# Retention, gated convolution and product-key expert layer for prompt and sample tokens

A Trainium2 kernel in raw Bass, and a series of changes to it. Each change is traced through the code, then its result is given.

The kernel runs one layer over eight tiles of 128 prompt tokens and one tile of 32 sample tokens, with the tiles in four groups; its stages are projections, retention with a gate, a gated convolution, an output projection onto the residual, and a product-key choice of experts whose outputs are summed. The sync, scalar, tensor and vector engines each hold a list of Python generators, and `advance` emits their instructions at numbered slots, on all but sync among the expert steps `g`. PE writes PSUM tensors such as `tp`, `mm`, `x1_ps` and `expert_sum`; the scalar and vector engines empty them into SBUF buffers that several stages share, such as `qkvg`, `x1` and `conv_out`. Slots fix the order within one engine only. Between engines the order comes from semaphores whose wait values are computed from the slots by functions such as `scores_before` and `turns_before`.

## The inputs

The reference program's inputs, by name, type and shape:

~~~text
x_prompt: float32 [1, 1024, 1024]
x_sample: float32 [1, 32, 1024]
state_ret: float32 [1, 1, 4, 128, 128]
state_conv: float32 [1, 1, 2, 512]
norm_mix_g: float32 [1, 1024]
w_in: float32 [1, 1024, 3584]
conv_w: float32 [1, 3, 512]
w_out: float32 [1, 1024, 1024]
norm_ffn_g: float32 [1, 1024]
peer_wq: float32 [1, 1024, 2048]
peer_keys1: float32 [1, 8, 128, 128]
peer_keys2: float32 [1, 8, 128, 128]
peer_u: float32 [1, 16384, 1024]
peer_v: float32 [1, 16384, 1024]
norm_final_g: float32 [1024]
~~~

## The kernel

This version passes the check below. Parts that the changes do not touch are left out, as marked.

~~~python
from contextlib import ExitStack
import concourse.bass as bass
from concourse import mybir
F32 = mybir.dt.float32
I32 = mybir.dt.int32
U32 = mybir.dt.uint32
ALU = mybir.AluOpType
ACT = mybir.ActivationFunctionType
AX_X = mybir.AxisListType.X
P = 128
D = 1024
KC = D // P
SEQ = 1024
DEC = 32
TOK = SEQ + DEC
TILES = SEQ // P
SAMPLE = TILES
H = 4
RET = H * P
CH = (D - RET) // P
PH = 8
BLK = 2 * PH
NK = 128
TOPK = 16
STEPS = PH * TOPK
QUADS = P // DEC
TOTAL = TILES * STEPS + STEPS // QUADS
RING = 7
BUFFERS = 3
UNIT = 256
RET_UNITS = 4 * RET // UNIT
CONV_UNITS = 3 * CH
EPS = 1e-6
LOWEST = -3.0e38
GROUPS = [(0, 1), (2, 3), (4, 5), (6, 7, SAMPLE)]
ORDERS = [(0, 1), (2, 3), (4, 5), (SAMPLE, 6, 7)]
RANK = {t: r for r, t in enumerate(t for order in ORDERS for t in order)}
FIRST = -2 * STEPS
LAST = TOTAL + 16
USE_AT = [24, 64, 24, 24]
USE_EVERY = 4
MIX_EVERY = 22
QUADS_AT = 7 * STEPS + 40
def rows_of(t):
    return P if t < SAMPLE else DEC
def group_of(t):
    return min(t // 2, len(GROUPS) - 1)
def base_of(j):
    return 2 * STEPS * (j - 1)
def width(j):
    return sum(rows_of(t) for t in GROUPS[j])
def column(t):
    return P * (t - GROUPS[group_of(t)][0])
def place(t):
    return ORDERS[group_of(t)].index(t)
def first_use_at(j):
    return base_of(j) + USE_AT[j]
def conv_at(j):
    return first_use_at(j) + USE_EVERY * RET_UNITS * (1 if j == 0 else len(GROUPS[j]))
def mix_at(t):
    j = group_of(t)
    if t == 1:
        return 4
    return conv_at(j) + (24 if j in (1, 2) else 4) + MIX_EVERY * place(t)
def out_at(t):
    j = group_of(t)
    return max(mix_at(t) + 22, conv_at(j) + USE_EVERY * CONV_UNITS + 2 + 10 * place(t))
def x_turn_at(t):
    if t < 2:
        return first_use_at(0) - 4 + 16 * t
    return first_use_at(group_of(t)) - 10 + 4 * place(t)
def residual_stays(t):
    return t < 2 or t in (2, 4)
TURNS = [(x_turn_at(t), t, "x") for t in RANK]
TURNS += [(out_at(0) + 10, 0, "first"), (mix_at(1) + 23, 0, "xn"), (out_at(1) + 13, 1, "xn")]
for j in range(1, len(GROUPS)):
    TURNS += [(out_at(ORDERS[j][-1]) + 12 + 3 * place(t), t, "xn") for t in ORDERS[j]]
TURNS.sort()
def x_turn(t):
    return [x[1:] for x in TURNS].index((t, "x"))
def last_turn_at(j):
    return max(x[0] for x in TURNS if group_of(x[1]) == j and x[2] == "xn")
PASSES = [(0, 0, (0,), -130, 4, 0), (0, 1, (0,), -106, 4, 0), (0, 2, (0,), 12, 3, 1), (0, 3, (0,), 22, 2, 1)]
PASSES += [(0, h, (0, 1), 43 + 14 * (h - 4), 3, 0) for h in range(4, PH)]
PASSES += [(0, h, (1,), 96 + 7 * h, 3, 0) for h in range(4)]
for j in range(1, len(GROUPS)):
    PASSES += [(j, h, GROUPS[j], last_turn_at(j) + 5 + 15 * h, 2, 0) for h in range(PH)]
SCORES = [(h, t) for _, h, tiles, *_ in PASSES for t in tiles]
CHOICES = [c for c in SCORES if c[1] != SAMPLE] + [c for c in SCORES if c[1] == SAMPLE]
def score(h, t):
    return SCORES.index((h, t))
def pick(h, t):
    return CHOICES.index((h, t))
def pass_of(h, t):
    return [n for n, p in enumerate(PASSES) if p[1] == h and t in p[2]][0]
def pass_end(n):
    return PASSES[n][3] + -(-2 * KC // PASSES[n][4])
def copy_at(n):
    return pass_end(n) + (PASSES[n][4] == 2)
def keys_at(h, t):
    n = pass_of(h, t)
    return copy_at(n) + 1 + (3 if t == SAMPLE else 7 * PASSES[n][2].index(t))
def scores_at(h, t):
    return keys_at(h, t) + (1 if PASSES[pass_of(h, t)][4] > 2 else 2)
def choose_at(h, t):
    if (h, t) == (1, 0):
        return 0
    return choose_at(PH - 1, t - 1) + 7 * (h + 1) if t == SAMPLE else scores_at(h, t) + 1
def passes_before(slot):
    return sum(p[3] < slot for p in PASSES)
def copies_before(slot):
    return sum(1 + (n == 0 or width(p[0]) > 2 * P) for n, p in enumerate(PASSES) if p[3] < slot)
def copied(n):
    return copies_before(PASSES[n][3] + 1)
def scores_before(slot):
    return sum(keys_at(h, t) < slot for h, t in SCORES)
def turns_before(slot):
    return sum(x[0] < slot for x in TURNS)
# ... lines 119 to 130 left out
USES = [uses_of(j) for j in range(len(GROUPS))]
USES_BEFORE = [sum(len(u) for u in USES[:j]) for j in range(len(GROUPS) + 1)]
def use_at(j, kind, unit, t=None):
    return [x[:3] for x in USES[j]].index((kind, unit, t))
# ... lines 135 to 141 left out
def taken(j, q):
    flat = [x[0] for u in USES[:j] for x in u] + [x[0] for x in USES[j][:q + 1]]
    by_act = flat[-1] in ("ret", "C")
    return "act" if by_act else "dve", sum((k in ("ret", "C")) == by_act for k in flat)
# ... lines 146 to 149 left out
STREAM = sorted(
# ... lines 151 to 154 left out
ITEM = {x[2:]: i for i, x in enumerate(STREAM)}
# ... lines 156 to 165 left out
GATES = sorted(((t, first, last) for t in range(TILES + 1) for first, last in batches_of(t)),
# ... lines 167 to 169 left out
def layer_kernel(nc, xT, x, w_ret, w_conv, w_out, wq, keysT, uv, g_mix, g_ffn, g_fin, conv_par,
                 ret_state, cos_sin, decay_p, decay_s, edge_p, edge_s, block_decay, ident, sel, iota,
                 y, out_ret_p, out_ret_s, out_conv_p, out_conv_s):
    with ExitStack() as ctx:
        def sb(name, shape, dt=F32):
            return ctx.enter_context(nc.sbuf_tensor(name, shape, dt))
        def sem(name):
            return ctx.enter_context(nc.semaphore(name))
# ... lines 178 to 237 left out
        def qk_of(t):
            return qkvg[:, t % 2, 0:2 * RET] if t < SAMPLE else x1[:, 0, :]
        def vg_of(t):
            return qkvg[:, t % 2, 2 * RET:] if t < SAMPLE else xn[:, 0, :]
        def k_dec_of(t):
# ... lines 243 to 245 left out
        def gatedT_of(t):
            return vg_of(t)[:, RET:].rearrange("p (h c) -> p h c", h=H)
        def x1_of(t):
            return x1[:, t % 2, :] if t < SAMPLE else xn_in[:, 0:D]
        def xn_of(t):
            return xn[:, t % 3, :] if t < SAMPLE else xn_in[:, D:2 * D]
        def scores_of(t, h):
            if t < SAMPLE:
                return scores[:, :, :]
            return qkvg[:, 0, h * 2 * NK:(h + 1) * 2 * NK].rearrange("p (s k) -> p s k", s=2)
        def cs_of(t):
            return state_s[:, 0:2, :] if t == 1 else cs_sb[:, :, :]
        def x_hat_of(t):
            return qk_of(t)
        def x_of(t):
            return x1[:, t % 2, :] if residual_stays(t) else qk_of(t)
        def state_of(t):
            return state_p if t < SAMPLE else state_s
        expert_sum = ctx.enter_context(nc.psum_tensor("expert_sum", [P, D], F32))
        x1_ps = ctx.enter_context(nc.psum_tensor("x1_ps", [P, D], F32))
        tp = ctx.enter_context(nc.psum_tensor("tp", [P, 2, 512], F32))
        mm = ctx.enter_context(nc.psum_tensor("mm", [P, 2, 512], F32))
        def bank_of(j, q):
            b = bank_index(j, q)
            return expert_sum[:, (b - 1) * 512:b * 512] if b else mm[:, 1, :]
        def pass_width(n):
            return sum(rows_of(t) for t in PASSES[n][2])
# ... lines 273 to 297 left out
        last_table = sem("last_table")
        x_ahead_in = [sem("x_ahead_in0"), sem("x_ahead_in1"), sem("x_ahead_in2")]
        ret_in = [sem(f"ret_in{u}") for u in range(RING)]
        stream_in = [sem(f"stream_in{b}") for b in range(BUFFERS)]
        x_in = [sem("x_in0"), sem("x_in1"), sem("x_in2")]
        cs_in, cs_second_in = sem("cs_in"), sem("cs_second_in")
        state_in = sem("state_in")
        state_out = sem("state_out")
        tails_ready, tails_out = sem("tails_ready"), sem("tails_out")
        x_squared, x_scaled = sem("x_squared"), sem("x_scaled")
        projected, act_took, dve_took = sem("projected"), sem("act_took"), sem("dve_took")
        TAKEN = dict(act=act_took, dve=dve_took)
        silu_done, rotated, qkT_ready, qkT_copied = (sem("silu_done"), sem("rotated"), sem("qkT_ready"),
                                                     sem("qkT_copied"))
        scores_ready, decayed_ready, ret_ready = sem("scores_ready"), sem("decayed_ready"), sem("ret_ready")
        ret_squared, ret_rooted, gated = sem("ret_squared"), sem("ret_rooted"), sem("gated")
        tanh_done = sem("tanh_done")
        gatedT_ready, gatedT_copied = sem("gatedT_ready"), sem("gatedT_copied")
        wout_done, x1_ready, x1_squared, xn_ready = (sem("wout_done"), sem("x1_ready"), sem("x1_squared"),
                                                     sem("xn_ready"))
        xnT_ready, xnT_copied = sem("xnT_ready"), sem("xnT_copied")
        queried, query_copied, keyed, keyed_copied = (sem("queried"), sem("query_copied"), sem("keyed"),
                                                      sem("keyed_copied"))
        scores_read, exp_in, exp_done, chosen, gate_ready = (sem("scores_read"), sem("exp_in"), sem("exp_done"),
                                                             sem("chosen"), sem("gate_ready"))
        quads_idx, quads_gate, quads_xn = sem("quads_idx"), sem("quads_gate"), sem("quads_xn")
# ... lines 324 to 331 left out
        CONSTS = [
            (edge_p_sb[:, :, :], edge_p), (decay_p_sb[:, :, :], decay_p), (iota_sb[:, :], iota),
            (edge_s_sb[:, :, :], edge_s), (decay_s_sb[:, :, :], decay_s),
        ]
        def wait(eng, s, value):
            if value > 0:
                eng.wait_ge(s, value)
        def advance(programs, slot):
            for p in programs:
                while p[1] <= slot:
                    p[1] = next(p[0], LAST + 1)
        def started(*generators):
            return [[g, FIRST - 1] for g in generators]
        def bc(ap, axis, n):
            ap = ap.unsqueeze(axis)
            shape = list(ap.shape)
            shape[axis] = n
            return ap.broadcast_to(shape)
        def x_loaded(eng, t):
            if residual_stays(t):
                eng.wait_ge(x_in[t % 2], 16 * (t // 2 + 1))
            elif t == SAMPLE:
                eng.wait_ge(x_ahead_in[2], 16)
            else:
                eng.wait_ge(x_ahead_in[t % 2], 16 * (t // 2) if t % 2 else 16)
        def y_stored(eng, t):
            eng.wait_ge(y_out[t % 3], 16 * (t // 3 + 1))
        def tile_of(g):
            return g // STEPS, g % STEPS
        def end_of(t):
# ... lines 362 to 368 left out
        def _(sp):
            def load_first():
                yield FIRST
                sp.dma_start(x1[:, 0, :], x[0:P, :]).then_inc(x_in[0], 16)
                for u in range(RING):
                    sp.dma_start(ring[:, u, :], w_ret[u]).then_inc(ret_in[u], 16)
                    if u == 1:
                        sp.dma_start(x1[:, 1, :], x[P:2 * P, :]).then_inc(x_in[1], 16)
                    if u == 3:
                        sp.dma_start(cs_sb[:, :, :], cos_sin[0:P, :, :]).then_inc(cs_in, 16)
# ... lines 379 to 381 left out
            def load_x_ahead(t):
                n, j = rows_of(t), group_of(t)
                yield first_use_at(j) - 22
                if residual_stays(t):
                    sp.wait_ge(sum_started, t - 1)
                    sp.dma_start(x1_of(t), x[t * P:(t + 1) * P, :]).then_inc(x_in[0], 16)
                    return
                sp.wait_ge(x1_ready, GROUPS[j][0])
                if t == SAMPLE:
                    sp.wait_ge(sum_started, 5)
                sp.dma_start(x_of(t)[0:n, :], x[t * P:t * P + n, :]).then_inc(x_ahead_in[2 if t == SAMPLE else t % 2], 16)
            def used(i):
                kind, j, n = STREAM[i][2:]
# ... lines 395 to 422 left out
                sp.dma_start(keys_sb[:, :, :], keysT).then_inc(keys_in, 16)
                sp.dma_start(cs_of(1), cos_sin[P:2 * P, :, :]).then_inc(cs_second_in, 16)
                sp.dma_start(g_fin_sb[:, :], g_fin).then_inc(g_fin_in, 16)
                yield base_of(1) + STEPS
                sp.wait_ge(rotated, 2)
                sp.dma_start(state_s[:, :, :], ret_state).then_inc(state_in, 16)
            def load_x(t):
                n, j = rows_of(t), group_of(t)
                rows = slice(t * P, t * P + n)
                if residual_stays(t):
                    return
                if t == SAMPLE:
                    yield conv_at(j) + USE_EVERY * CONV_UNITS
                    sp.wait_ge(projected, USES_BEFORE[j + 1])
                elif t == 6:
                    yield mix_at(SAMPLE) + 20
                    sp.wait_ge(gated, RANK[SAMPLE] + 1)
                    sp.wait_ge(sum_started, t - 1)
                else:
                    yield base_of(j) + (STEPS + 2 if t % 2 else 12)
                    sp.wait_ge(sum_started, t - 1)
                sp.dma_start(x1_of(t)[0:n, :], x[rows, :]).then_inc(x_in[2 if t == SAMPLE else t % 2], 16)
            def load_cs(t):
                if t < 2:
                    return
                n, r = rows_of(t), place(t)
                yield mix_at(t) - (16 if r else 10)
                sp.wait_ge(rotated, RANK[t])
                sp.dma_start(cs_sb[0:n, :, :], cos_sin[t * P:t * P + n, :, :]).then_inc(cs_in, 16)
            def store_y(t):
# ... lines 453 to 456 left out
            def store_states():
# ... lines 458 to 462 left out
                yield mix_at(7) + 20
                sp.wait_ge(gated, TILES + 1)
                sp.dma_start(out_ret_p, state_p[:, :, :]).then_inc(state_out, 16)
                sp.dma_start(out_ret_s, state_s[:, :, :]).then_inc(state_out, 16)
# ... lines 467 to 495 left out
        def _(act):
# ... lines 497 to 500 left out
            def norm(t):
                n, r = rows_of(t), RANK[t]
                yield x_turn_at(t) - 3
                x_loaded(act, t)
                wait(act, x1_ready, GROUPS[group_of(t)][0])
                if t == SAMPLE:
                    y_stored(act, 3)
                if r == 0:
                    act.wait_ge(root_table, 1)
                else:
                    act.wait_ge(x_scaled, 2 * r)
                act.activation(vg_of(t)[0:n, :], x_of(t)[0:n, :], ACT.Square,
                               accum_out=stat[0:n, 8:9]).then_inc(x_squared, 1)
                act.wait_ge(x_squared, 2 * r + 1)
                act.activation(stat[0:n, 8:9], stat[0:n, 8:9], ACT.Sqrt, bias=eps_sb[0:n, :],
                               scale=1.0 / D).then_inc(x_squared, 1)
            def projection(j):
                for q, (kind, unit, t, slot) in enumerate(USES[j]):
                    if kind not in ("ret", "C"):
                        continue
                    yield slot if slot in range(4) else slot + 4
                    act.wait_ge(projected, USES_BEFORE[j] + q + 1)
                    bank = bank_of(j, q)
                    if kind == "C":
                        if unit:
                            act.wait_ge(dve_took, taken(j, q - 1)[1])
                        act.activation(gate_c[:, 0:width(j)], bank[:, 0:width(j)], ACT.Copy).then_inc(act_took, 1)
                        continue
                    n, at = rows_of(t), (unit % 4) * UNIT
                    if unit in (0, 4):
                        wait(act, x1_ready, GROUPS[j][0])
                        if t == SAMPLE:
                            act.wait_ge(sum_started, 5)
                            y_stored(act, 3)
                    dst = qk_of(t) if unit < 4 else vg_of(t)
                    act.activation(dst[0:n, at:at + UNIT], bank[0:n, 0:UNIT], ACT.Copy).then_inc(act_took, 1)
            def retention(t):
                n, r, j = rows_of(t), RANK[t], group_of(t)
                at = mix_at(t)
                yield at
                act.wait_ge(act_took, taken(j, use_at(j, "ret", RET_UNITS - 1, t))[1])
                if scores_before(at):
                    act.wait_ge(first_keyed, 2)
                    wait(act, keyed, scores_before(at) - 1)
                act.activation(qT[0:n, :], vg_of(t)[0:n, RET:], ACT.Tanh, scale=0.5).then_inc(tanh_done, 1)
                yield at + 5
                for i in range(2):
                    act.wait_ge(qkT_ready, 2 * r + i + 1)
                    act.activation(qkT[:, i * H:(i + 1) * H, 0:n],
                                   tp[:, i, :].rearrange("p (h c) -> p h c", h=H)[:, :, 0:n],
                                   ACT.Copy).then_inc(qkT_copied, 1)
                yield at + 16
                act.wait_ge(ret_squared, r + 1)
                act.activation(stat[0:n, 0:H], stat[0:n, 0:H], ACT.Sqrt, bias=eps_sb[0:n, :],
                               scale=1.0 / P).then_inc(ret_rooted, 1)
                yield at + 20
                act.wait_ge(gatedT_ready, r + 1)
                act.activation(gatedT_of(t)[:, :, 0:n], mm[:, 0, :].rearrange("p (h c) -> p h c", h=H)[:, :, 0:n],
                               ACT.Copy).then_inc(gatedT_copied, 1)
            def out(t):
                n, r, j = rows_of(t), RANK[t], group_of(t)
                at = out_at(t)
                yield at + 10
                if r == 0:
                    half = D // 2
                    act.wait_ge(x1_half, 1)
                    act.activation(xn_of(t)[:, 0:half], x1_of(t)[:, 0:half], ACT.Square,
                                   accum_out=stat[:, 6:7]).then_inc(first_squared, 1)
                    act.wait_ge(first_squared, 1)
                    act.activation(stat[:, 7:8], stat[:, 6:7], ACT.Identity, bias=eps_sb[:, :],
                                   scale=1.0 / D).then_inc(first_squared, 1)
                    act.wait_ge(x1_ready, 1)
                    act.activation(xn_of(t)[:, half:], x1_of(t)[:, half:], ACT.Square,
                                   accum_out=stat[:, 4:5]).then_inc(x1_squared, 1)
                    act.wait_ge(x1_squared, 1)
                    act.wait_ge(first_squared, 2)
                    act.activation(stat[:, 4:5], stat[:, 4:5], ACT.Sqrt, bias=stat[:, 7:8],
                                   scale=1.0 / D).then_inc(x1_squared, 1)
                    return
                act.wait_ge(x1_ready, r + 1)
                if 3 <= t < SAMPLE:
                    y_stored(act, t - 3)
                act.activation(xn_of(t)[0:n, :], x1_of(t)[0:n, :], ACT.Square,
                               accum_out=stat[0:n, 4:5]).then_inc(x1_squared, 1)
                act.wait_ge(x1_squared, 2 * r + 1)
                act.activation(stat[0:n, 4:5], stat[0:n, 4:5], ACT.Sqrt, bias=eps_sb[0:n, :],
                               scale=1.0 / D).then_inc(x1_squared, 1)
            def turn_round(c):
                slot, t, of = TURNS[c]
                n = rows_of(t)
                if of == "x":
                    return
                if of == "xn":
                    dst = xnT_of_group(group_of(t))[:, :, column(t):column(t) + n]
                else:
                    dst = xnT_of_first()
                for i in range(2):
                    yield slot + 2 + i
                    act.wait_ge(xnT_ready, 2 * c + i + 1)
                    act.activation(dst[:, i * 4:(i + 1) * 4, :],
                                   tp[:, i, :].rearrange("p (h c) -> p h c", h=4)[:, :, 0:n],
                                   ACT.Copy).then_inc(xnT_copied, 1)
            def queries():
                for m, (j, h, tiles, *_) in enumerate(PASSES):
                    yield copy_at(m)
                    act.wait_ge(silu_done, sum(mix_at(t) < copy_at(m) for t in RANK))
                    w = pass_width(m)
                    if m == 0:
                        for s in range(2):
                            act.wait_ge(queried, s + 1)
                            act.activation(queryT(m, s), query_bank(m, s), ACT.Copy).then_inc(query_copied, 1)
                        continue
                    act.wait_ge(queried, 2 * (m + 1))
                    act.wait_ge(first_keyed, 2)
                    wait(act, keyed, score(h, tiles[0]) - 1)
                    if w <= 2 * P:
                        act.activation(qT[:, :].rearrange("p (s c) -> p s c", s=2)[:, :, 0:w],
                                       mm[:, PASSES[m][5], :].rearrange("p (s c) -> p s c", s=2)[:, :, 0:w],
                                       ACT.Copy).then_inc(query_copied, 1)
                    else:
                        for s in range(2):
                            act.activation(queryT(m, s), query_bank(m, s), ACT.Copy).then_inc(query_copied, 1)
            def score_copies():
                for c, (h, t) in enumerate(SCORES):
                    if c == 0:
                        continue
                    n = rows_of(t)
                    yield scores_at(h, t)
                    act.wait_ge(keyed, c)
                    if t < SAMPLE:
                        wait(act, scores_read, pick(h, t) - 1)
                    act.activation(scores_of(t, h)[0:n, :, :], tp[0:n, c % 2, 0:2 * NK].rearrange("p (s k) -> p s k", s=2),
                                   ACT.Copy).then_inc(keyed_copied, 1)
            def exponentials():
                for t, first, last in GATES:
                    n = rows_of(t)
                    yield choose_at(last, t) + 6
                    act.wait_ge(exp_in, pick(last, t) + 1)
                    g = gate[0:n, t % 4, first * TOPK:(last + 1) * TOPK]
                    act.activation(g, g, ACT.Exp).then_inc(exp_done, 1)
            def quads():
                yield QUADS_AT
                y_stored(act, 5)
                act.wait_ge(xn_ready, RANK[SAMPLE] + 1)
                for q in range(QUADS):
                    act.activation(xn[q * DEC:(q + 1) * DEC, 2, :], xn_of(SAMPLE)[0:DEC, :],
                                   ACT.Copy).then_inc(quads_xn, 1)
            def finish(t):
                n = rows_of(t)
                yield end_of(t)
                if t == SAMPLE:
# ... lines 652 to 658 left out
                    act.activation(stat[0:n, 6:7], stat[0:n, 6:7], ACT.Sqrt, bias=eps_sb[0:n, :],
                                   scale=1.0 / D).then_inc(sum_squared, 1)
                    return
                act.wait_ge(slot_free, end_of(t))
                act.activation(sum_T[t][:, :, :], expert_sum[:, :].rearrange("p (k t) -> p k t", k=KC),
                               ACT.Copy).then_inc(sum_copied, 1)
                yield end_of(t) + 3
                act.wait_ge(sum_back, t + 1)
                act.activation(xn[0:n, t % 3, :], x1_ps[0:n, :], ACT.Square,
                               accum_out=stat[0:n, 6:7]).then_inc(sum_squared, 1)
                act.wait_ge(sum_squared, 2 * t + 1)
                act.activation(stat[0:n, 6:7], stat[0:n, 6:7], ACT.Sqrt, bias=eps_sb[0:n, :],
                               scale=1.0 / D).then_inc(sum_squared, 1)
            programs = started(*[finish(t) for t in range(TILES + 1)],
                               *[norm(t) for t in RANK], *[projection(j) for j in range(4)],
                               *[stage(t) for t in RANK for stage in (retention, out)],
                               *[turn_round(c) for c in range(len(TURNS))],
                               queries(), score_copies(), exponentials(), quads())
            for slot in range(FIRST, 0):
                advance(programs, slot)
            for g in range(TOTAL):
                act.wait_ge(dotted, g + 1)
                d = dots[:, g % RING:g % RING + 1]
                act.activation(d, d, ACT.Gelu_apprx_tanh).then_inc(gelu_done, 1)
                t, k = tile_of(g)
                if t == SAMPLE:
                    if k == 0:
# ... lines 686 to 690 left out
                act.activation(w, d, ACT.Copy,
                               scale=gate[:, 1 if t == SAMPLE else t % 4, k:k + 1]).then_inc(weighed, 1)
                act.wait_ge(weighed, g + 1)
                v = ring[:, g % RING, D:2 * D]
                act.activation(v, v, ACT.Copy, scale=w).then_inc(scaled, 1)
                advance(programs, g)
            for slot in range(TOTAL, LAST + 1):
# ... lines 698 to 709 left out
            def projection(j):
                xnj = xn_of_group(j)
                w = width(j)
                for q, (kind, unit, t, slot) in enumerate(USES[j]):
                    yield slot
                    before = bank_before(j, q)
                    if before is not None:
                        who, count = taken(j, before)
                        pe.wait_ge(TAKEN[who], count)
                    elif j:
                        by_act, by_dve = taken_all(j - 1)
                        pe.wait_ge(act_took, by_act)
                        pe.wait_ge(dve_took, by_dve)
                        pe.wait_ge(query_copied, copied(max(m for m, p in enumerate(PASSES) if p[5] == 1)))
                    bank = bank_of(j, q)
                    if kind == "ret":
                        if t == GROUPS[j][0] or j == 0:
                            weight = item_in("ret", j, unit, t).rearrange("p (k n) -> p k n", k=KC)
                        n, at = rows_of(t), column(t)
                        for k in range(KC):
                            yield slot if slot in range(4) else slot + k // 3
                            if k in (0, KC // 2):
                                pe.wait_ge(xnT_copied, 2 * x_turn(t) + 1 + k // (KC // 2))
                            ins = pe.matmul(bank[0:n, 0:UNIT], xnj[:, k, at:at + n], weight[:, k, :],
                                            start=(k == 0), stop=(k == KC - 1))
                    else:
                        if unit == 0:
                            pe.wait_ge(xnT_copied, 2 * x_turn(ORDERS[j][-1]) + 2)
                        if unit % 2 == 0:
                            item = item_in("conv", j, unit // 2).rearrange("p (u k n) -> p u k n", u=2, k=KC)
                        for k in range(KC):
                            yield slot + k // 3
                            ins = pe.matmul(bank[:, 0:w], item[:, unit % 2, k, :], xnj[:, k, :],
                                            start=(k == 0), stop=(k == KC - 1))
                    ins.then_inc(projected, 1)
# ... lines 745 to 780 left out
            def out(t):
                n, r, j = rows_of(t), RANK[t], group_of(t)
                at = out_at(t)
                for k in range(KC):
                    yield at + k
                    if k == 0:
                        pe.wait_ge(gatedT_copied, r + 1)
                        pe.wait_ge(dve_took, taken_all(j)[1])
                        wait(pe, x1_ready, r)
                        wait(pe, y_ready, y_before_out(j))
                    lhsT = gatedT_of(t)[:, k, 0:n] if k < H else conv_out[:, k - H, column(t):column(t) + n]
                    for i in range(2):
                        ins = pe.matmul(x1_ps[0:n, i * 512:(i + 1) * 512], lhsT,
                                        w_out_sb[:, k, i * 512:(i + 1) * 512], start=(k == 0), stop=(k == KC - 1))
                ins.then_inc(wout_done, 1)
# ... lines 796 to 806 left out
            def turn_round(c):
                slot, t, of = TURNS[c]
                n = rows_of(t)
                src = x_hat_of(t) if of == "x" else xn_of(t)
                yield slot
                if c == 0:
                    pe.wait_ge(ident_in, 16)
                if of == "xn":
                    pe.wait_ge(xn_ready, RANK[t] + 1)
                wait(pe, xnT_copied, 2 * c)
                scores_left_tp(scores_before(slot))
                retained = [r for t0, r in RANK.items() if mix_at(t0) + 15 <= slot]
                if retained:
                    pe.wait_ge(ret_squared, max(retained) + 1)
                for i in range(2):
                    yield slot + i
                    if of == "x":
                        pe.wait_ge(x_scaled, 2 * RANK[t] + i + 1)
                    if of == "first":
                        pe.wait_ge(xn_ready if i else xn_half, 1)
                    for k in range(4 * i, 4 * i + 4):
                        ins = pe.transpose(tp[:, i, k % 4 * P:k % 4 * P + n], src[0:n, k * P:(k + 1) * P],
                                           ident_sb[0:n, 0:n])
                    ins.then_inc(xnT_ready, 1)
            def queries():
                for m, (j, h, tiles, slot, pace, _) in enumerate(PASSES):
                    yield slot
                    pe.wait_ge(xnT_copied, 2 * turns_before(slot))
                    if m == 0:
                        pe.wait_ge(keys_in, 16)
                    else:
                        pe.wait_ge(query_copied, copied(m - 1))
                    if j == 0:
                        by_act, by_dve = taken_at(slot)
                        pe.wait_ge(act_took, by_act)
                        pe.wait_ge(dve_took, by_dve)
                    if pass_width(m) > 2 * P:
                        by_act, by_dve = taken_all(j)
                        pe.wait_ge(act_took, by_act)
                        pe.wait_ge(dve_took, by_dve)
                    weight = item_in("wq", m, h).rearrange("p (b k n) -> p b k n", b=2, k=KC)
                    for s in range(2):
                        for k in range(KC):
                            yield slot + (KC * s + k) // pace
                            ins = pe.matmul(query_bank(m, s), weight[:, s, k, :], xnT_of_pass(m)[:, k, :],
                                            start=(k == 0), stop=(k == KC - 1))
                        ins.then_inc(queried, 1)
# ... lines 854 to 929 left out
        def _(dve):
            done = [0]
            def op(ins):
                ins.then_inc(dve_op, 1)
                done[0] += 1
            def settle():
                dve.wait_ge(dve_op, done[0])
# ... lines 937 to 939 left out
            def norm(t):
                n, r, j, c = rows_of(t), RANK[t], group_of(t), x_turn(t)
                yield x_turn_at(t) - 1
                dve.wait_ge(x_squared, 2 * r + 2)
                op(dve.reciprocal(stat[0:n, 9:10], stat[0:n, 8:9]))
                settle()
                for i in range(2):
                    cols = slice(i * D // 2, (i + 1) * D // 2)
                    dve.tensor_scalar(x_hat_of(t)[0:n, cols], x_of(t)[0:n, cols], stat[0:n, 9:10], None,
                                      ALU.mult).then_inc(x_scaled, 1)
                for i in range(2):
                    yield x_turn_at(t) + 2 + i
                    if r == 0 and i == 0:
                        dve.wait_ge(g_mix_in, 16)
                    wait(dve, projected, USES_BEFORE[j])
                    dve.wait_ge(xnT_ready, 2 * c + i + 1)
                    dve.tensor_tensor(xn_of_group(j)[:, i * 4:(i + 1) * 4, column(t):column(t) + n],
                                      tp[:, i, :].rearrange("p (h c) -> p h c", h=4)[:, :, 0:n],
                                      bc(g_mix_sb[:, i * 4:(i + 1) * 4], 2, n), ALU.mult).then_inc(xnT_copied, 1)
            def conv(j):
                w, sample = width(j), SAMPLE in GROUPS[j]
# ... lines 961 to 963 left out
                for c in range(CH):
# ... lines 965 to 990 left out
                        settle()
                    last = j == len(GROUPS) - 1
                    ins = dve.tensor_copy(new_tail[:, c, 0, :], taps[:, prompt:prompt + 2])
                    if sample:
                        ins.then_inc(tails_ready, 1)
                        dve.tensor_copy(new_tail[:, c, 1, :], taps[:, length:length + 2]).then_inc(tails_ready, 1)
                    else:
                        op(ins)
                    yield USES[j][qb][3] + 4
                    dve.wait_ge(projected, USES_BEFORE[j] + qb + 1)
                    for a, b, shift in pieces:
                        ins = dve.tensor_tensor(conv_out[:, c, a:b], bank_of(j, qb)[:, a:b],
                                                conv_y[:, a + shift:b + shift], ALU.mult)
                        if b < w:
                            op(ins)
                    ins.then_inc(dve_took, 1)
            def retention(t):
                n, r, j = rows_of(t), RANK[t], group_of(t)
                at = mix_at(t)
# ... lines 1010 to 1023 left out
                dve.wait_ge(act_took, taken(j, use_at(j, "ret", 3, t))[1])
                wait(dve, queried, 2 * passes_before(at))
                wait(dve, gatedT_ready, r)
                op(dve.tensor_tensor(rot[0:n], qk, bc(cs[0:n, 0, :], 1, 2 * H), ALU.mult))
                op(dve.tensor_tensor(swap[0:n, :, 0:half], qk[:, :, half:P],
                                     bc(cs[0:n, 1, 0:half], 1, 2 * H), ALU.mult))
                yield at + 1
                op(dve.tensor_tensor(swap[0:n, :, half:P], qk[:, :, 0:half],
                                     bc(cs[0:n, 1, half:P], 1, 2 * H), ALU.mult))
                settle()
                dve.tensor_tensor(rot[0:n], rot[0:n], swap[0:n], ALU.add).then_inc(rotated, 1)
                yield at + 3
                dve.wait_ge(rotated, r + 1)
                op(dve.tensor_tensor(k_dec[0:n], rot[0:n, H:, :], bc(edge[0:n, 1, :], 2, P), ALU.mult))
                yield at + 4
                dve.wait_ge(tanh_done, r + 1)
                g = vg_of(t)[0:n, RET:]
                dve.scalar_tensor_tensor(g, qT[0:n, :], 1.0, g, ALU.add, ALU.mult).then_inc(silu_done, 1)
                yield at + 8
                dve.wait_ge(scores_ready, r + 1)
                settle()
                dve.tensor_tensor(decayed[0:n, :, 0:n], mm[0:n, 0, :].rearrange("p (h c) -> p h c", h=H)[:, :, 0:n],
                                  decay[:, :, :], ALU.mult).then_inc(decayed_ready, 1)
                yield at + 14
                dve.wait_ge(ret_ready, r + 1)
                o = ret_o[0:n]
                op(dve.tensor_tensor(o, tp[0:n, 0, :].rearrange("p (h c) -> p h c", h=H),
# ... lines 1051 to 1060 left out
                settle()
                dve.tensor_reduce(stat[0:n, 0:H], sq, AX_X, ALU.add).then_inc(ret_squared, 1)
                yield at + 17
                dve.wait_ge(ret_rooted, r + 1)
                op(dve.reciprocal(stat[0:n, 0:H], stat[0:n, 0:H]))
                settle()
                op(dve.tensor_tensor(o, o, bc(stat[0:n, 0:H], 2, P), ALU.mult))
                settle()
                dve.wait_ge(silu_done, r + 1)
                dve.scalar_tensor_tensor(o, o, 0.5, g.rearrange("p (h c) -> p h c", h=H),
                                         ALU.mult, ALU.mult).then_inc(gated, 1)
            def out(t):
                n, r, j = rows_of(t), RANK[t], group_of(t)
                at = out_at(t)
                yield at + 9
                if r == 0:
                    x1t = x1_of(t)
                    for i in range(2):
                        cols = slice(i * D // 2, (i + 1) * D // 2)
                        dve.wait_ge(wout_done, i + 1)
                        dve.tensor_tensor(x1t[:, cols], x1t[:, cols], x1_ps[:, cols],
                                          ALU.add).then_inc(x1_ready if i else x1_half, 1)
                    yield at + 11
                    dve.wait_ge(x1_squared, 2)
                    op(dve.reciprocal(stat[:, 5:6], stat[:, 4:5]))
                    settle()
                    dve.wait_ge(g_ffn_in, 16)
                    for i in range(2):
                        cols = slice(i * D // 2, (i + 1) * D // 2)
                        dve.scalar_tensor_tensor(xn_of(t)[:, cols], x1t[:, cols], stat[:, 5:6], g_ffn_sb[:, cols],
                                                 ALU.mult, ALU.mult).then_inc(xn_ready if i else xn_half, 1)
                    return
                dve.wait_ge(wout_done, r + 2)
                dve.wait_ge(x_in[2 if t == SAMPLE else t % 2], 16 if t == SAMPLE else 16 * (t // 2 + 1))
                x1t = x1_of(t)[0:n, :]
                dve.tensor_tensor(x1t, x1t, x1_ps[0:n, :], ALU.add).then_inc(x1_ready, 1)
                yield at + 11
                dve.wait_ge(x1_squared, 2 * r + 2)
                op(dve.reciprocal(stat[0:n, 5:6], stat[0:n, 4:5]))
                settle()
                dve.scalar_tensor_tensor(xn_of(t)[0:n, :], x1t, stat[0:n, 5:6], g_ffn_sb[0:n, :],
                                         ALU.mult, ALU.mult).then_inc(xn_ready, 1)
            def best16(values, indices, s, rest, read=None):
                op(dve.max(values[:, 0:8], s))
# ... lines 1105 to 1116 left out
            def first_choice():
                yield choose_at(0, 0)
                for s in range(2):
                    dve.wait_ge(first_keyed, s + 1)
                    values, scored, rest = top_v[:, s, :], tp[:, s, 0:NK], left[:, s * NK:(s + 1) * NK]
                    op(dve.max(values[:, 0:8], scored))
# ... lines 1123 to 1211 left out
            def quads():
                yield QUADS_AT
                steps = STEPS // QUADS
                dve.wait_ge(chosen, PH * (TILES + 1))
                dve.wait_ge(gate_ready, len(GATES))
                for q in range(QUADS):
                    rows, cols = slice(q * DEC, (q + 1) * DEC), slice(q * steps, (q + 1) * steps)
                    dve.tensor_copy(idx[rows, 1, 0:steps], idx[0:DEC, SAMPLE % 4, cols]).then_inc(quads_idx, 1)
                    dve.tensor_copy(gate[rows, 1, 0:steps], gate[0:DEC, SAMPLE % 4, cols]).then_inc(quads_gate, 1)
# ... lines 1221 to 1257 left out
_OUTS = [("y", (TOK, D)), ("ret_p", (P, H, P)), ("ret_s", (P, H, P)), ("conv_p", (P, CH, 2)), ("conv_s", (P, CH, 2))]
def constants():
# ... lines 1260 to 1278 left out
    sel = np.tile(np.eye(DEC, dtype=f), (QUADS, 1))
    iota = np.tile(np.arange(TOPK, dtype=f), (P, 1))
    return dict(cos_sin=cos_sin, decay_p=dp, decay_s=ds, edge_p=ep, edge_s=es, ident=eye, sel=sel, iota=iota), (cp, cs)
def kernel(x_prompt, x_sample, state_ret, state_conv, norm_mix_g, w_in, conv_w, w_out, norm_ffn_g, peer_wq,
# ... lines 1283 to 1312 left out
    for name, v in data.items():
        v = np.ascontiguousarray(v)
        arrays[f"in_{name}"] = v
        aps[name] = nc.dram_tensor(f"in_{name}", v.shape, mybir.dt.from_np(v.dtype), kind="ExternalInput").ap()
    outs = [nc.dram_tensor(f"out_{n}", s, F32, kind="ExternalOutput").ap() for n, s in _OUTS]
# ... lines 1318 to 1328 left out
~~~

## The check

Each version is built for the chip and then run in the instruction-level simulator with its race detector on. The run must end, and the outputs must be finite and agree with the reference within bounds. A version can fail by a data race (a PSUM bank conflict among them), a semaphore race, a deadlock, NaN or inf, wrong values, a read of memory that it has not written, or a refusal by the build. The simulator fills memory that was never written with NaN and refuses most reads of bytes that still belong to an earlier tile.

## Change 1, to the kernel above

~~~diff
--- before.py
+++ after.py
@@ -40,7 +40,7 @@
 USE_AT = [24, 64, 24, 24]
 USE_EVERY = 4
 MIX_EVERY = 22
-QUADS_AT = 7 * STEPS + 40
+QUADS_AT = 7 * STEPS + 100
 def rows_of(t):
     return P if t < SAMPLE else DEC
 def group_of(t):
@@ -71,6 +71,10 @@
     return first_use_at(group_of(t)) - 10 + 4 * place(t)
 def residual_stays(t):
     return t < 2 or t in (2, 4)
+def waits_aside(t):
+    return t in (3, 7)
+def aside_until(t):
+    return STEPS * (t - 2) + 2
 TURNS = [(x_turn_at(t), t, "x") for t in RANK]
 TURNS += [(out_at(0) + 10, 0, "first"), (mix_at(1) + 23, 0, "xn"), (out_at(1) + 13, 1, "xn")]
 for j in range(1, len(GROUPS)):
@@ -84,7 +88,7 @@
 PASSES += [(0, h, (0, 1), 43 + 14 * (h - 4), 3, 0) for h in range(4, PH)]
 PASSES += [(0, h, (1,), 96 + 7 * h, 3, 0) for h in range(4)]
 for j in range(1, len(GROUPS)):
-    PASSES += [(j, h, GROUPS[j], last_turn_at(j) + 5 + 15 * h, 2, 0) for h in range(PH)]
+    PASSES += [(j, h, GROUPS[j], last_turn_at(j) + 5 + 16 * h, 2, 0) for h in range(PH)]
 SCORES = [(h, t) for _, h, tiles, *_ in PASSES for t in tiles]
 CHOICES = [c for c in SCORES if c[1] != SAMPLE] + [c for c in SCORES if c[1] == SAMPLE]
 def score(h, t):
@@ -99,13 +103,13 @@
     return pass_end(n) + (PASSES[n][4] == 2)
 def keys_at(h, t):
     n = pass_of(h, t)
-    return copy_at(n) + 1 + (3 if t == SAMPLE else 7 * PASSES[n][2].index(t))
+    return copy_at(n) + 1 + (3 if t == SAMPLE else (8 if PASSES[n][0] else 7) * PASSES[n][2].index(t))
 def scores_at(h, t):
     return keys_at(h, t) + (1 if PASSES[pass_of(h, t)][4] > 2 else 2)
 def choose_at(h, t):
     if (h, t) == (1, 0):
         return 0
-    return choose_at(PH - 1, t - 1) + 7 * (h + 1) if t == SAMPLE else scores_at(h, t) + 1
+    return choose_at(PH - 1, t - 1) + 12 * (h + 1) if t == SAMPLE else scores_at(h, t) + 1
 def passes_before(slot):
     return sum(p[3] < slot for p in PASSES)
 def copies_before(slot):
@@ -258,7 +262,16 @@
         def x_hat_of(t):
             return qk_of(t)
         def x_of(t):
+            if waits_aside(t):
+                return conv_out[:, :, :].rearrange("p c n -> p (c n)")[:, 0:D]
             return x1[:, t % 2, :] if residual_stays(t) else qk_of(t)
+        def residual_in(eng, t):
+            if waits_aside(t):
+                eng.wait_ge(x_moved, sum(waits_aside(i) for i in range(t + 1)))
+            elif t == SAMPLE:
+                eng.wait_ge(x_in[2], 16)
+            else:
+                eng.wait_ge(x_in[t % 2], 16 * sum(i % 2 == t % 2 and not waits_aside(i) for i in range(t + 1)))
         def state_of(t):
             return state_p if t < SAMPLE else state_s
         expert_sum = ctx.enter_context(nc.psum_tensor("expert_sum", [P, D], F32))
@@ -304,7 +317,7 @@
         state_in = sem("state_in")
         state_out = sem("state_out")
         tails_ready, tails_out = sem("tails_ready"), sem("tails_out")
-        x_squared, x_scaled = sem("x_squared"), sem("x_scaled")
+        x_squared, x_scaled, x_moved = sem("x_squared"), sem("x_scaled"), sem("x_moved")
         projected, act_took, dve_took = sem("projected"), sem("act_took"), sem("dve_took")
         TAKEN = dict(act=act_took, dve=dve_took)
         silu_done, rotated, qkT_ready, qkT_copied = (sem("silu_done"), sem("rotated"), sem("qkT_ready"),
@@ -349,7 +362,7 @@
             return ap.broadcast_to(shape)
         def x_loaded(eng, t):
             if residual_stays(t):
-                eng.wait_ge(x_in[t % 2], 16 * (t // 2 + 1))
+                residual_in(eng, t)
             elif t == SAMPLE:
                 eng.wait_ge(x_ahead_in[2], 16)
             else:
@@ -429,7 +442,7 @@
             def load_x(t):
                 n, j = rows_of(t), group_of(t)
                 rows = slice(t * P, t * P + n)
-                if residual_stays(t):
+                if residual_stays(t) or waits_aside(t):
                     return
                 if t == SAMPLE:
                     yield conv_at(j) + USE_EVERY * CONV_UNITS
@@ -600,6 +613,11 @@
                     act.activation(dst[:, i * 4:(i + 1) * 4, :],
                                    tp[:, i, :].rearrange("p (h c) -> p h c", h=4)[:, :, 0:n],
                                    ACT.Copy).then_inc(xnT_copied, 1)
+            def move_x(t):
+                yield aside_until(t)
+                act.wait_ge(sum_started, t - 1)
+                act.wait_ge(x_scaled, 2 * RANK[t] + 2)
+                act.activation(x1_of(t), x_of(t), ACT.Copy).then_inc(x_moved, 1)
             def queries():
                 for m, (j, h, tiles, *_) in enumerate(PASSES):
                     yield copy_at(m)
@@ -673,7 +691,7 @@
                                *[norm(t) for t in RANK], *[projection(j) for j in range(4)],
                                *[stage(t) for t in RANK for stage in (retention, out)],
                                *[turn_round(c) for c in range(len(TURNS))],
-                               queries(), score_copies(), exponentials(), quads())
+                               move_x(3), move_x(7), queries(), score_copies(), exponentials(), quads())
             for slot in range(FIRST, 0):
                 advance(programs, slot)
             for g in range(TOTAL):
@@ -997,6 +1015,8 @@
                     else:
                         op(ins)
                     yield USES[j][qb][3] + 4
+                    if c == 0:
+                        wait(dve, x_moved, sum(waits_aside(t) for t in range(GROUPS[j][-1] + 1)))
                     dve.wait_ge(projected, USES_BEFORE[j] + qb + 1)
                     for a, b, shift in pieces:
                         ins = dve.tensor_tensor(conv_out[:, c, a:b], bank_of(j, qb)[:, a:b],
@@ -1091,7 +1111,7 @@
                                                  ALU.mult, ALU.mult).then_inc(xn_ready if i else xn_half, 1)
                     return
                 dve.wait_ge(wout_done, r + 2)
-                dve.wait_ge(x_in[2 if t == SAMPLE else t % 2], 16 if t == SAMPLE else 16 * (t // 2 + 1))
+                residual_in(dve, t)
                 x1t = x1_of(t)[0:n, :]
                 dve.tensor_tensor(x1t, x1t, x1_ps[0:n, :], ALU.add).then_inc(x1_ready, 1)
                 yield at + 11
~~~

This change loads the residuals of tiles 3 and 7 into `conv_out`, copies them to `x1` in `move_x`, makes `conv` wait on `x_moved`, and respaces `PASSES`, `keys_at`, `choose_at` and `QUADS_AT`. Two things are to be checked: whether `conv_out` is written by `conv` only after `move_x` has read it, and whether no slot from `keys_at` meets a slot of `TURNS` on `tp`.

On the vector engine `conv` runs `wait(dve, x_moved, ...)` before its channel-0 product: group 1 asks for 1 and group 3 for 2. `move_x(3)` and `move_x(7)` give these counts, each raised by the copy that reads `conv_out`. Later channels follow in the same queue, so `conv_out` is written after it is read.

Group 1's passes start at 216 + 16h and `keys_at(h, 2)` comes ten slots later, so `keys_at(3, 2)` is 274. `x_turn_at(5)` is 280 - 10 + 4, also 274. This score has index 22, so `c % 2` places it in `tp[:, 0]`, where the turn's `i = 0` transposes go.

`scores_before` tests `keys_at(h, t) < slot` and `turns_before` tests `x[0] < slot`; at equal slots neither counts the other. The vector read of `tp[:, 0, :]` waits on `xnT_ready`, which only transposes raise, so PE's score write can meet it in one bank, a collision by the Trainium skill's PSUM page. `keys_at(5, 5)` and `x_turn_at(6)` also meet, at 530, later in slot order.

Verdict: it fails with a data race.

Result: the version failed with a data race.

~~~text
PsumBankConflict: PSUM bank conflict (core 0): DVE READ(tp) and the earlier PE WRITE(tp) both use PSUM bank 4, partitions 0-31, and nothing orders them: the earlier instruction is PE instruction #3248 and engine DVE is only synchronized with PE instructions through #3246. Two engines may not access one 2048-byte PSUM bank within the same 32-partition quadrant at the same time, reads included and whether or not their bytes overlap (here partitions 0-127 on PE and 0-127 on DVE): the bank is one single-ported RAM per partition and the hardware does not arbitrate. On trn2 the NEFF runs to completion and NRT reports TRAINIUM_NC_ERROR_TYPE_PSUM_COLLISION (NRT_EXEC_COMPLETED_WITH_ERR, code 1004), a colliding read can return corrupted data and a colliding Activation or DVE write is mostly dropped; measured for every pairing of a PE write, an Activation read or write and a DVE read or write in one block, clean across quadrants and across banks. Order the two with a semaphore wait, or put them on different banks. (neuron-cc's scheduler fences such pairs, in a pass concourse does not run; Tile serializes the accesses to each PSUM bank.)
[cut]
~~~

## Change 2, to the kernel above

~~~diff
--- before.py
+++ after.py
@@ -311,7 +311,6 @@
                                                      sem("qkT_copied"))
         scores_ready, decayed_ready, ret_ready = sem("scores_ready"), sem("decayed_ready"), sem("ret_ready")
         ret_squared, ret_rooted, gated = sem("ret_squared"), sem("ret_rooted"), sem("gated")
-        tanh_done = sem("tanh_done")
         gatedT_ready, gatedT_copied = sem("gatedT_ready"), sem("gatedT_copied")
         wout_done, x1_ready, x1_squared, xn_ready = (sem("wout_done"), sem("x1_ready"), sem("x1_squared"),
                                                      sem("xn_ready"))
@@ -539,10 +538,8 @@
                 at = mix_at(t)
                 yield at
                 act.wait_ge(act_took, taken(j, use_at(j, "ret", RET_UNITS - 1, t))[1])
-                if scores_before(at):
-                    act.wait_ge(first_keyed, 2)
-                    wait(act, keyed, scores_before(at) - 1)
-                act.activation(qT[0:n, :], vg_of(t)[0:n, RET:], ACT.Tanh, scale=0.5).then_inc(tanh_done, 1)
+                g = vg_of(t)[0:n, RET:]
+                act.activation(g, g, ACT.Silu).then_inc(silu_done, 1)
                 yield at + 5
                 for i in range(2):
                     act.wait_ge(qkT_ready, 2 * r + i + 1)
@@ -1035,10 +1032,6 @@
                 yield at + 3
                 dve.wait_ge(rotated, r + 1)
                 op(dve.tensor_tensor(k_dec[0:n], rot[0:n, H:, :], bc(edge[0:n, 1, :], 2, P), ALU.mult))
-                yield at + 4
-                dve.wait_ge(tanh_done, r + 1)
-                g = vg_of(t)[0:n, RET:]
-                dve.scalar_tensor_tensor(g, qT[0:n, :], 1.0, g, ALU.add, ALU.mult).then_inc(silu_done, 1)
                 yield at + 8
                 dve.wait_ge(scores_ready, r + 1)
                 settle()
@@ -1067,8 +1060,8 @@
                 op(dve.tensor_tensor(o, o, bc(stat[0:n, 0:H], 2, P), ALU.mult))
                 settle()
                 dve.wait_ge(silu_done, r + 1)
-                dve.scalar_tensor_tensor(o, o, 0.5, g.rearrange("p (h c) -> p h c", h=H),
-                                         ALU.mult, ALU.mult).then_inc(gated, 1)
+                dve.tensor_tensor(o, o, vg_of(t)[0:n, RET:].rearrange("p (h c) -> p h c", h=H),
+                                  ALU.mult).then_inc(gated, 1)
             def out(t):
                 n, r, j = rows_of(t), RANK[t], group_of(t)
                 at = out_at(t)
~~~

This change replaces the Tanh into `qT` and the vector step that followed it by one in-place Silu on the scalar engine, and drops `tanh_done` and the factor 0.5. Two things are to be checked: whether `vg_of(t)[0:n, RET:]` holds the full silu when `gated` is computed, and whether every wait on `silu_done` can be met now that the scalar engine raises it.

The old pair left `(tanh(g/2) + 1) * g`, twice the silu, and the factor 0.5 halved it. Now `act.activation(g, g, ACT.Silu)` writes the silu itself, after the `act_took` wait for the tile's last ret unit, and `gated` multiplies by it alone, so the product is unchanged. The Silus are issued at `mix_at` = -196, 4, 152, 174, 368, 390, 636, 658 and 680, which is `RANK` order, so `silu_done` at `r + 1` names this tile.

The vector engine waits for that count at `at + 17`, on another queue. `queries` waits on the scalar engine itself, for the tiles with `mix_at(t) < copy_at(m)`. Those Silus stand in earlier slots, ahead in a queue that the Trainium skill's PSUM page calls strict FIFO, so the wait never asks for an instruction behind it.

`retention` no longer writes `qT`, so the `keyed` waits dropped with the Tanh protected nothing that is left. The increment and the only printed wait on `tanh_done` go together.

Verdict: it passes the check.

Result: the version passed the check.

## Change 3, to the kernel above

~~~diff
--- before.py
+++ after.py
@@ -68,9 +68,14 @@
 def x_turn_at(t):
     if t < 2:
         return first_use_at(0) - 4 + 16 * t
-    return first_use_at(group_of(t)) - 10 + 4 * place(t)
+    j = group_of(t)
+    return first_use_at(j) + [(-10, -6), (-10, -6), (-10, -3), (-10, -4, 0)][j][place(t)]
 def residual_stays(t):
     return t < 2 or t in (2, 4)
+def waits_aside(t):
+    return t in (3, 7)
+def aside_until(t):
+    return STEPS * (t - 2) + 2
 TURNS = [(x_turn_at(t), t, "x") for t in RANK]
 TURNS += [(out_at(0) + 10, 0, "first"), (mix_at(1) + 23, 0, "xn"), (out_at(1) + 13, 1, "xn")]
 for j in range(1, len(GROUPS)):
~~~

This change gives `x_turn_at` a table of offsets, which moves the turns of tiles 5, 6 and 7 to later slots, and adds `waits_aside` and `aside_until` without calling them. Two things are to be checked: whether each moved turn's `xnT_copied` count can be reached before `projection` needs it, and whether each moved turn and the scores placed by `keys_at` take `tp` one after the other.

`turn_round` transposes in its slot and the next. Tile 5 now turns at 277 and 278, tile 6 at 532 and 533, ahead of their groups' `first_use_at` of 280 and 536. Tile 7 turns at 536 and 537; the use at 536 is tile 6's, which fetches `weight` under `t == GROUPS[j][0]`, and uses are `USE_EVERY` = 4 slots apart. `TURNS` keeps its sorted order, so every `xnT_copied` count that `projection` waits for stands and can be reached.

Group 2's passes start at 432 + 15h and `keys_at(h, 4)` comes ten slots later, so `keys_at(6, 4)` is 532, the slot tile 6's turn now has. That score has index 32 + 12 = 44, so it uses `tp[:, 0]`, as the `i = 0` transposes do.

`scores_before` needs `keys_at(h, t) < slot` and `turns_before` needs `x[0] < slot`; neither counts the other at 532. The vector read in `norm` waits on `xnT_ready`, raised by the transposes alone. PE's score write and that read share a bank unordered, which the Trainium skill's PSUM page lists as a collision.

Verdict: it fails with a data race.

Result: the version failed with a data race.

~~~text
PsumBankConflict: PSUM bank conflict (core 0): DVE READ(tp) and the earlier PE WRITE(tp) both use PSUM bank 4, partitions 0-31, and nothing orders them: the earlier instruction is PE instruction #5908 and engine DVE is only synchronized with PE instructions through #5906. Two engines may not access one 2048-byte PSUM bank within the same 32-partition quadrant at the same time, reads included and whether or not their bytes overlap (here partitions 0-127 on PE and 0-127 on DVE): the bank is one single-ported RAM per partition and the hardware does not arbitrate. On trn2 the NEFF runs to completion and NRT reports TRAINIUM_NC_ERROR_TYPE_PSUM_COLLISION (NRT_EXEC_COMPLETED_WITH_ERR, code 1004), a colliding read can return corrupted data and a colliding Activation or DVE write is mostly dropped; measured for every pairing of a PE write, an Activation read or write and a DVE read or write in one block, clean across quadrants and across banks. Order the two with a semaphore wait, or put them on different banks. (neuron-cc's scheduler fences such pairs, in a pass concourse does not run; Tile serializes the accesses to each PSUM bank.)
[cut]
~~~

## Change 4, to the kernel above

~~~diff
--- before.py
+++ after.py
@@ -71,6 +71,10 @@
     return first_use_at(group_of(t)) - 10 + 4 * place(t)
 def residual_stays(t):
     return t < 2 or t in (2, 4)
+def waits_aside(t):
+    return t in (3, 7)
+def aside_until(t):
+    return STEPS * (t - 2) + 2
 TURNS = [(x_turn_at(t), t, "x") for t in RANK]
 TURNS += [(out_at(0) + 10, 0, "first"), (mix_at(1) + 23, 0, "xn"), (out_at(1) + 13, 1, "xn")]
 for j in range(1, len(GROUPS)):
@@ -258,7 +262,16 @@
         def x_hat_of(t):
             return qk_of(t)
         def x_of(t):
+            if waits_aside(t):
+                return conv_out[:, :, :].rearrange("p c n -> p (c n)")[:, 0:D]
             return x1[:, t % 2, :] if residual_stays(t) else qk_of(t)
+        def residual_in(eng, t):
+            if waits_aside(t):
+                eng.wait_ge(x_moved, sum(waits_aside(i) for i in range(t + 1)))
+            elif t == SAMPLE:
+                eng.wait_ge(x_in[2], 16)
+            else:
+                eng.wait_ge(x_in[t % 2], 16 * sum(i % 2 == t % 2 and not waits_aside(i) for i in range(t + 1)))
         def state_of(t):
             return state_p if t < SAMPLE else state_s
         expert_sum = ctx.enter_context(nc.psum_tensor("expert_sum", [P, D], F32))
@@ -304,7 +317,7 @@
         state_in = sem("state_in")
         state_out = sem("state_out")
         tails_ready, tails_out = sem("tails_ready"), sem("tails_out")
-        x_squared, x_scaled = sem("x_squared"), sem("x_scaled")
+        x_squared, x_scaled, x_moved = sem("x_squared"), sem("x_scaled"), sem("x_moved")
         projected, act_took, dve_took = sem("projected"), sem("act_took"), sem("dve_took")
         TAKEN = dict(act=act_took, dve=dve_took)
         silu_done, rotated, qkT_ready, qkT_copied = (sem("silu_done"), sem("rotated"), sem("qkT_ready"),
@@ -349,7 +362,7 @@
             return ap.broadcast_to(shape)
         def x_loaded(eng, t):
             if residual_stays(t):
-                eng.wait_ge(x_in[t % 2], 16 * (t // 2 + 1))
+                residual_in(eng, t)
             elif t == SAMPLE:
                 eng.wait_ge(x_ahead_in[2], 16)
             else:
@@ -429,7 +442,7 @@
             def load_x(t):
                 n, j = rows_of(t), group_of(t)
                 rows = slice(t * P, t * P + n)
-                if residual_stays(t):
+                if residual_stays(t) or waits_aside(t):
                     return
                 if t == SAMPLE:
                     yield conv_at(j) + USE_EVERY * CONV_UNITS
@@ -600,6 +613,11 @@
                     act.activation(dst[:, i * 4:(i + 1) * 4, :],
                                    tp[:, i, :].rearrange("p (h c) -> p h c", h=4)[:, :, 0:n],
                                    ACT.Copy).then_inc(xnT_copied, 1)
+            def move_x(t):
+                yield aside_until(t)
+                act.wait_ge(sum_started, t - 1)
+                act.wait_ge(x_scaled, 2 * RANK[t] + 2)
+                act.activation(x1_of(t), x_of(t), ACT.Copy).then_inc(x_moved, 1)
             def queries():
                 for m, (j, h, tiles, *_) in enumerate(PASSES):
                     yield copy_at(m)
@@ -673,7 +691,7 @@
                                *[norm(t) for t in RANK], *[projection(j) for j in range(4)],
                                *[stage(t) for t in RANK for stage in (retention, out)],
                                *[turn_round(c) for c in range(len(TURNS))],
-                               queries(), score_copies(), exponentials(), quads())
+                               move_x(3), move_x(7), queries(), score_copies(), exponentials(), quads())
             for slot in range(FIRST, 0):
                 advance(programs, slot)
             for g in range(TOTAL):
@@ -1091,7 +1109,7 @@
                                                  ALU.mult, ALU.mult).then_inc(xn_ready if i else xn_half, 1)
                     return
                 dve.wait_ge(wout_done, r + 2)
-                dve.wait_ge(x_in[2 if t == SAMPLE else t % 2], 16 if t == SAMPLE else 16 * (t // 2 + 1))
+                residual_in(dve, t)
                 x1t = x1_of(t)[0:n, :]
                 dve.tensor_tensor(x1t, x1t, x1_ps[0:n, :], ALU.add).then_inc(x1_ready, 1)
                 yield at + 11
~~~

This change loads the residuals of tiles 3 and 7 into `conv_out` and copies them to `x1` in `move_x`, with `x_moved` and `residual_in` replacing the `x_in` waits. Two things are to be checked: whether the counts that `residual_in` expects on `x_in` match the loads that remain, and whether `conv` writes `conv_out` only after `move_x` has finished reading it.

`x_in[0]` is raised by the loads of tiles 0, 2, 4 and 6, all of which stay, and `residual_in` asks for 16, 32, 48 and 64. On `x_in[1]` the loads of tiles 3 and 7 go, through `or waits_aside(t)`; tiles 1 and 5 remain and are asked for at 16 and 32. Tiles 3 and 7 ask `x_moved` for 1 and 2, one per `move_x`. The counts agree.

`move_x(7)` stands on the scalar engine at `aside_until(7)` = 128 * 5 + 2 = 642 and reads the first 1024 columns of `conv_out`. `conv_at(3)` is 632, with three units per channel four slots apart, so the channel-0 product into `conv_out[:, c, a:b]` falls between slots 636 and 644 on the vector engine. Slots order nothing across engines.

The wait printed before that product is on `projected`, a PE count. `x_moved` is new in this diff, and the vector engine waits on it only in `out`, after the convolution. So `conv` can overwrite tile 7's residual while the copy still reads it.

Verdict: it fails with a data race.

Result: the version failed with a data race.

~~~text
RaceCondition: Single-core race (core 0)
WRITE(conv_out) without proper synchronization with prior op READ(conv_out) which is Activation instruction #2209, but this WRITE is only synchronized with Activation instructions through #2203.
Prior Instruction I-9248 : ACT Activation wait:S[x_scaled]>=18 out=[dt.float32@x1_set+1024:[[2048, 128], [1, 1024]]] in=[dt.float32@conv_out_set:[[1152, 128], [1, 1024]], 0, 1, 0] func=ActivationFunctionType.Copy  update:S[x_moved]++1
Current Instruction I-29096 : DVE TensorTensor wait:S[projected]>=111 out=[dt.float32@conv_out_set:[[1152, 128], [1, 256]]] in=[dt.float32@mm_set+512:[[1024, 128], [1, 256]], dt.float32@conv_tmp_set:[[584, 128], [1, 256]]] op=AluOpType.mult  update:S[dve_op]++1
~~~

## Change 5, on top of change 2

~~~diff
--- before.py
+++ after.py
@@ -600,7 +600,6 @@
             def queries():
                 for m, (j, h, tiles, *_) in enumerate(PASSES):
                     yield copy_at(m)
-                    act.wait_ge(silu_done, sum(mix_at(t) < copy_at(m) for t in RANK))
                     w = pass_width(m)
                     if m == 0:
                         for s in range(2):
~~~

This change removes from the scalar engine's `queries` the wait on `silu_done` that came before each query copy. Two things are to be checked: whether every remaining reader of `qT` is finished, by some other wait, before a query copy overwrites it, and whether the reads of `vg_of(t)` in `retention` stay ordered after the Silu without this wait.

In the version it starts from, no printed line of `retention` reads or writes `qT`, so what a query copy can overwrite is an earlier query that a score still needs. Score 0 raises `first_keyed`, and score `c` brings `keyed` to `c`, as `act.wait_ge(keyed, c)` in `score_copies` shows. After pass 0, which has no score before it, each copy waits for `first_keyed` at 2 and `keyed` at `score(h, tiles[0]) - 1`. For group 0's pass of head 4 that is 3, so scores 0 to 3 are finished. The removed wait counted Silus, which touch only `vg_of(t)`.

The Silu reads the gate after its `act_took` wait. The vector multiply that raises `gated` still has `dve.wait_ge(silu_done, r + 1)` directly before it, and one Silu per tile in `RANK` order still raises that count.

The removed wait sat on the scalar engine, for that engine's own increments. PE's next pass still waits for `query_copied`, and the bank that a query copy reads is guarded by `queried`; both waits stay.

Verdict: it passes the check.

Result: the version passed the check.
